# A change to a kernel

A Trainium2 kernel in raw Bass. Each change is traced through the code before it is run; then its result is given, and at the end why.

## The inputs

From the reference program:

~~~python
D_MODEL = 1024
BATCH = 1
SEQ = 512
DEPTH = 1
CHUNK = 64
CONV_CH = D_MODEL
CONV_WIDTH = 31
SG_WIDTH = D_MODEL
SG_HEADS = 8
SG_HEAD_DIM = SG_WIDTH // SG_HEADS
SG_BLOCK = 128
N_GROUPS = 4
EXPERTS_PER_GROUP = 8
N_EXPERTS = N_GROUPS * EXPERTS_PER_GROUP
TOP_K = 2
D_EXPERT = D_MODEL // 2
EXPERT_BLOCK = 256
IN_COLS = 2 * CONV_CH + 2 * SG_WIDTH + 2 * D_MODEL
EPS = 1e-6
N_HEADS_A = 8
HEAD_DIM_A = 64
N_IDX_HEADS = 16
IDX_DIM = 64
TOPK_MAX = 256
N_HEADS_B = 8
QK_NOPE_DIM = 64
QK_ROPE_DIM = 32
V_DIM_B = 64
Q_LORA = 384
KV_LORA = 256
D_MIX = N_HEADS_A * HEAD_DIM_A + N_HEADS_B * V_DIM_B
D_FF = 2816
ROPE_THETA = 10000.0
Q_BLOCK = 128
PROJ_SIZES = (
    N_HEADS_A * HEAD_DIM_A,
    HEAD_DIM_A,
    HEAD_DIM_A,
    N_IDX_HEADS * IDX_DIM,
    IDX_DIM,
    N_IDX_HEADS,
    Q_LORA,
    KV_LORA,
    QK_ROPE_DIM,
)
D_PROJ = sum(PROJ_SIZES)
_drawn_inputs = setup_inputs
def setup_inputs(seed=0):
    out = dict(first_inputs(seed))
    for name, value in second_inputs(seed + 1).items():
        if name != "x":
            out[name + "_2"] = value
    return out
def setup_inputs(seed=0):
    import zlib
    import numpy as np
    out = dict(_drawn_inputs(seed))
    spreads = {}
    factors = {'conv_ln_g': 2.897,
     'sg_ln_g': 3.708,
     'sg_ln_b': 3.307,
     'b_sg': 4.55,
     'b_router_group': 3.818,
     'b_router_expert': 4.312,
     'g_q_lat_2': 5.801,
     'g_kv_lat_2': 3.269,
     'g_ffn2_2': 3.158}
    for name, (base, spread) in spreads.items():
        noise = np.random.default_rng([zlib.crc32(name.encode()), seed]).standard_normal(out[name].shape)
        drawn = base * np.exp(spread * noise) if base else spread * noise
        out[name] = __import__('jax').numpy.asarray(drawn.astype(out[name].dtype))
    for name, factor in factors.items():
        out[name] = (out[name] * factor).astype(out[name].dtype)
    return out
~~~

## The kernel

This version passes the check below. Parts that the changes do not touch are left out, as marked.

~~~python
from contextlib import ExitStack
import numpy as np
import concourse.bass as bass
from concourse import mybir
P = 128
T = 512
TT = T // P
D = 1024
KT = D // P
EPS = 1e-6
CONV_W = 31
PAD = CONV_W - 1
# ... lines 13 to 17 left out
EXPERTS = GROUPS * PER_GROUP
D_EXP = 512
TOP = 2
CAP, CAP_BITS = 64, 6
PASSES = (TOP * T) // CAP + EXPERTS
# ... lines 23 to 30 left out
HA, HDA, HI, HB = 8, 64, 16, 8
# ... lines 32 to 39 left out
CK, CN = 2, 512
# ... lines 41 to 59 left out
K_ID, K_ONE, K_UP, K_RA, K_RB = 0, 128, 256, 384, 512
K_CB = 640
# ... lines 62 to 66 left out
K_N = K_CA + 4 * T
# ... lines 68 to 102 left out
def program(nc, A, out):
    with ExitStack() as ctx:
# ... lines 105 to 109 left out
        const = sb("const", K_N)
# ... lines 111 to 140 left out
        ident, ones = const[:, K_ID:K_ID + P], const[:, K_ONE:K_ONE + P]
# ... lines 142 to 164 left out
        AR = 25600
        with ExitStack() as c1:
            hhi_ = c1.enter_context(nc.sbuf_tensor("h_hi", [P, KT * T], F32R))
            hlo_ = c1.enter_context(nc.sbuf_tensor("h_lo", [P, KT * T], F32R))
            with nc.sbuf_tensor("arena1", [P, AR + 112], F32) as ar1:
                pass
            row_weight, small = ar1[:, AR:AR + PASSES + 4], ar1[:, AR + PASSES + 4:AR + 112]
# ... lines 172 to 186 left out
        with nc.sbuf_tensor("expert_input", [P, 2 * KT * T], F32) as hx_:
# ... lines 188 to 207 left out
        rows_tok = xT_[:, :].rearrange("p (t d) -> p t d", d=D)
# ... lines 209 to 220 left out
        y_tok = hx_[:, :].rearrange("p (t j d) -> p t j d", t=TT, j=TOP)
# ... lines 222 to 225 left out
        heT = [raw_[:, 1536 + b * 256:1792 + b * 256].rearrange("p (c m) -> p c m", m=P) for b in range(2)]
        y_row = [raw_[:, 2048 + b * 512:2560 + b * 512] for b in range(2)]
        psum = ctx.enter_context(nc.psum_tensor("psum", [P, 8, T], F32))
# ... lines 229 to 278 left out
        lo_r = sem("act_lo_ready")
# ... lines 280 to 292 left out
        def square(eng, src, gain=1.0):
            if cnt["sq_act"] >= 2:
                eng.wait_ge(sq_u, cnt["sq_act"] - 1)
            eng.activation(sq[:, cnt["sq_act"] % 2, :], src, ACT.Square, scale=gain).then_inc(sq_r, 1)
            cnt["sq_act"] += 1
        def squares(eng, src, tile_wait, n=KT, gain=None):
# ... lines 299 to 301 left out
        def sum_squares(eng, b, n=KT):
            for k in range(n):
                eng.wait_ge(sq_r, cnt["sq_pe"] + 1)
                eng.matmul(psum[:, b, :], ones, sq[:, cnt["sq_pe"] % 2, :], start=(k == 0),
                           stop=(k == n - 1)).then_inc(sq_u, 1)
                cnt["sq_pe"] += 1
        def root(eng, b, width=D):
            eng.wait_ge(sq_u, cnt["sq_act"])
            eng.activation(stat_std[:, :], psum[:, b, :], ACT.Sqrt, bias=eps_col, scale=1.0 / width).then_inc(std_r, 1)
        def inverse(eng):
# ... lines 312 to 317 stand in the diff
            else:
                group_read(eng, ROWS_G[stage] + half)
        def turn_half(eng, bt, half, ready=None):
            for t in range(TT):
                if ready is not None:
                    ready(t)
                for k in range(4 * half, 4 * half + 4):
                    mm = eng.transpose(psum[:, bt + k % 4, t * P:(t + 1) * P], rows_tok[:, t, k * P:(k + 1) * P], ident)
                    if t == TT - 1:
                        mm.then_inc(rows_t, 1)
        def turned_high(eng, n, bt, gain, ks):
            for k in ks:
                eng.wait_ge(rows_t, n * KT + k + 1)
                eng.activation(hhi[:, k, :], psum[:, bt + k % 4, :], ACT.Identity, scale=gain[:, k:k + 1]).then_inc(hi_r, 1)
        def turned_low(eng, n, bt, gain, ks):
            for k in ks:
                eng.wait_ge(hi_r, n * KT + k + 1)
                eng.scalar_tensor_tensor(out=hlo[:, k, :], in0=psum[:, bt + k % 4, :], scalar=gain[:, k:k + 1],
                                         in1=hhi[:, k, :].bitcast(F32), op0=ALU.mult, op1=ALU.subtract).then_inc(lo_r, 1)
# ... lines 337 to 340 left out
        def square_half(eng, stage, half, ts):
            for t in ts:
                rows_ready(eng, stage, half, t)
                square_row(eng, junk[:, :], rows_tok[:, t, half * HALF:half * HALF + HALF],
# ... lines 345 to 348 left out
        def root_of_halves(eng, means):
            eng.wait_ge(mean_r, means)
            eng.wait_ge(rsq_r, cnt["rsq"])
            for t in range(TT):
                eng.activation(stat(X_SQ, t), stat(R_B, t), ACT.Sqrt, bias=stat(R_SUM, t), scale=1.0 / D).then_inc(rroot_r, 1)
# ... lines 354 to 360 left out
        def spread(eng, n, bt):
            eng.wait_ge(diag_r, n)
            eng.matmul(psum[:, bt, :], ones, diag, start=True, stop=True).then_inc(bc_r, 1)
# ... lines 364 to 367 left out
        def first_group(eng, c0, g, n, ready, spread_at, ms=range(4)):
            bt = 4 * ((g + 1) % 2)
            group_read(eng, g - 2)
            for k in range(4):
                eng.wait_ge(lo_r, n * KT + max(2 if n == 4 else 4, 2 * k + 2))
# ... lines 373 to 378 left out
        def load_chunk(eng, c, slot, src, second=None, n2=0):
# ... lines 380 to 386 left out
        def split_hi(eng, c0, k, i=0, step=0, up=None, n=CN):
# ... lines 388 to 393 left out
            eng.activation(whi[:, (c0 + k) % SPLIT, :, 0:n], raw[:, slot, :, 0:n], ACT.Copy).then_inc(w_hi, 1)
        def split_lo(eng, c0, k, i=0, step=0, n=CN):
# ... lines 396 to 403 left out
        def mul_chunk(eng, c0, k, g, kts, xh, xl, first, last, i=0, step=0, ms=range(4)):
# ... lines 405 to 412 left out
        def mul_group(eng, c0, g, xh, xl, i=0, step=0):
# ... lines 414 to 454 left out
        def sp_block1(sp):
            sp.dma_start(const[:, 0:K_UP], A["consts"][:, 0:K_UP]).then_inc(consts_in, 16)
# ... lines 457 to 474 left out
            sp.dma_start(const[:, K_UP:K_N], A["consts"][:, K_UP:K_N]).then_inc(tables_in, 16)
# ... lines 476 to 486 left out
            for c in range(18, 48):
                load_in(c)
                if c in (20, 24, 28, 32):
                    r = c - 20
                    sp.wait_ge(pad_r, 3)
                    sp.dma_start(y_dram.rearrange("(p r) d -> p r d", p=P)[:, r:r + 4, :],
                                 junk[:, :].unsqueeze(1).to_broadcast([P, 4, HALF])).then_inc(moe["prepared"], 16)
# ... lines 494 to 513 left out
        def mul_rows(eng, c, g, kts, xh, xl, first, last):
# ... lines 515 to 517 left out
            for a, t in tiles_:
                f = slice(t * P, t * P + P)
                o, kt, end = bank(g, t), kts[a], last and a == CK - 1
# ... lines 521 to 526 left out
        def pe_block1(pe):
# ... lines 528 to 538 left out
            def turn_vectors():
                pe.wait_ge(vec_in, 16 * (len(at) + 1))
                pe.wait_ge(lo_r, KT)
# ... lines 542 to 555 left out
            def sum_spatial():
                pe.wait_ge(wsg_r, 2)
                for q in range(2):
                    mm = pe.matmul(psum[:, 2 + q, :], ones, wsgT[:, 4 * q:4 * q + 4, :].rearrange("p h q -> p (h q)"),
# ... lines 560 to 595 left out
            for g in range(N_IN):
# ... lines 597 to 602 left out
                if g == 8:
                    pe.wait_ge(rows_r, 4)
                if g == 9:
# ... lines 606 to 611 stand in the diff
                    mul_chunk(pe, C_IN + 4 * g, k, g, (2 * k, 2 * k + 1), hhi, hlo, k == 0, k == 3)
                    between(4 * g + k)
            for g in (G_SGO, G_SGO + 1):
# ... lines 615 to 617 left out
                for k in range(4):
                    if g == G_SGO:
                        pe.wait_ge(lo_r, KT + 2 * k + 2)
# ... lines 621 to 638 left out
            for g in (G_CVO, G_CVO + 1):
                group_read(pe, g - 2)
                pe.wait_ge(c_r, 4 if g == G_CVO else KT)
                for k in range(4):
                    if g == G_CVO:
                        pe.wait_ge(lo_r, 2 * KT + 2 * k + 2)
                    mul_chunk(pe, C_CVO + 4 * (g - G_CVO), k, g, (2 * k, 2 * k + 1), shi, slo, k == 0, k == 3)
            for g in (G_WO, G_WO + 1):
                group_read(pe, g - 2)
                for k in range(4):
                    if g == G_WO:
                        pe.wait_ge(lo_r, 3 * KT + 2 * k + 2)
# ... lines 651 to 663 left out
        def act_block1(act):
# ... lines 665 to 681 left out
            def first_taps(g):
                group_read(act, g)
                act.wait_ge(pad_r, 1)
                for c in (2 * g, 2 * g + 1):
                    act.activation(conv[:, c, :], a_pad[:, c, 0:T], ACT.Identity, bias=col("conv_b", c),
                                   scale=conv_w[:, c, 0:1]).then_inc(conv_0, 1)
# ... lines 688 to 699 left out
            def root_rows(n, sum_, dst):
                act.wait_ge(rsq_r, TT + n * TT)
                act.activation(stat(dst), stat(sum_), ACT.Sqrt, bias=eps_col, scale=1.0 / D).then_inc(rroot_r, 1)
            def norm_rows(rows, i, scale, off):
                t = i % TT
                act.wait_ge(rinv_r, TT + i // TT + 1)
                act.activation(rows[:, t, :], rows[:, t, :], ACT.Identity, bias=stat(off, t), scale=stat(scale, t)).then_inc(
                    rn_r, 1)
            def gate_high(hs):
                for h in hs:
                    act.wait_ge(s_r, h + 1)
                    act.activation(shi[:, h, :], u[:, h, :], ACT.Copy).then_inc(hi_r, 1)
            def mix_high(ks):
                for k in ks:
                    act.wait_ge(m_r, k + 1)
                    act.activation(hhi[:, k, :], ga[:, k, :], ACT.Copy).then_inc(hi_r, 1)
            def conv_act(k):
                act.wait_ge(rows_t, 2 * KT + k + 1)
                act.activation(conv[:, k, :], psum[:, k, :], ACT.Silu, bias=col("conv_ln_b", k),
                               scale=col("conv_ln_g", k)).then_inc(c_r, 1)
            def conv_high(k):
                act.wait_ge(c_r, k + 1)
                act.activation(shi[:, k, :], conv[:, k, :], ACT.Copy).then_inc(hi_r, 1)
            act.dma_start(mix_rows[0:KT, :], A["norm_mix_g"].rearrange("o (k p) -> (o k) p", p=P)).then_inc(mixg_in, 16)
            act.wait_ge(eps_r, 1)
            for t in range(TT):
                act.wait_ge(rsq_r, t + 1)
                act.activation(stat(X_INV, t), stat(X_SQ, t), ACT.Sqrt, bias=eps_col, scale=1.0 / D).then_inc(rroot_r, 1)
                act.wait_ge(rinv_r, t + 1)
                act.activation(xn_tok[:, t, :], x_tok[:, t, :], ACT.Identity, scale=stat(X_INV, t)).then_inc(rn_r, 1)
            split_hi(act, C_IN, 0, up=0)
            act.wait_ge(vec_r, 1)
            for k in range(KT):
                act.wait_ge(rows_t, k + 1)
                act.activation(hhi[:, k, :], psum[:, k, :], ACT.Identity, scale=mix_gain[:, k:k + 1]).then_inc(hi_r, 1)
# ... lines 735 to 785 left out
            for k in range(4):
                act.wait_ge(rows_t, 3 * KT + k + 1)
                act.activation(xt_part[k], psum[:, k, :], ACT.Copy).then_inc(xt_a, 1)
            for t in range(TT):
                x1_ready(act, 0, t)
                act.wait_ge(rsq_r, 3 * TT + t)
                if t == 0:
                    act.wait_ge(moe["prepared"], 64)
                act.activation(junk[:, :], x1_tok[:, t, 0:HALF], ACT.Square, accum_out=stat(R_A, t)).then_inc(rsq_r, 1)
        def dve_block1(dve):
            dve.wait_ge(vec_t, 1)
            dve.tensor_copy(mix_gain[:, :], psum[:, 7, 0:KT]).then_inc(vec_r, 1)
            def x_square(t):
                dve.wait_ge(x_in[t], 16)
                dve.tensor_tensor_reduce(out=x_squares[:, t, :], in0=x_tok[:, t, :], in1=x_tok[:, t, :], op0=ALU.mult,
                                         op1=ALU.add, scale=1.0, scalar=0.0, accum_out=stat(X_SQ, t)).then_inc(rsq_r, 1)
# ... lines 802 to 810 left out
            for k in range(KT):
                dve.wait_ge(hi_r, k + 1)
                dve.scalar_tensor_tensor(out=hlo[:, k, :], in0=psum[:, k, :], scalar=mix_gain[:, k:k + 1],
                                         in1=hhi[:, k, :].bitcast(F32), op0=ALU.mult, op1=ALU.subtract).then_inc(lo_r, 1)
# ... lines 815 to 824 left out
            done = [0]
            def convolve(n):
                for i in range(done[0], min(done[0] + n, KT * (CONV_W - 1))):
                    pair, r = i // (2 * (CONV_W - 1)), i % (2 * (CONV_W - 1))
# ... lines 829 to 855 left out
            def gate_low(hs):
                for h in hs:
                    dve.wait_ge(hi_r, KT + h + 1)
                    dve.tensor_tensor(slo[:, h, :], u[:, h, :], shi[:, h, :].bitcast(F32), ALU.subtract).then_inc(lo_r, 1)
            def conv_low(k):
                dve.wait_ge(hi_r, 2 * KT + k + 1)
                dve.tensor_tensor(slo[:, k, :], conv[:, k, :], shi[:, k, :].bitcast(F32), ALU.subtract).then_inc(lo_r, 1)
            def mix_low(ks):
                for k in ks:
                    dve.wait_ge(hi_r, 3 * KT + k + 1)
                    dve.tensor_tensor(hlo[:, k, :], ga[:, k, :], hhi[:, k, :].bitcast(F32), ALU.subtract).then_inc(lo_r, 1)
# ... lines 867 to 942 left out
        def residual_rows(dve, stage, half, used, scale=None, ts=range(TT)):
            g = ROWS_G[stage] + half
            for t in ts:
# ... lines 946 to 949 left out
                rows = rows_tok[:, t, half * HALF:half * HALF + HALF]
                if scale is None:
                    ins = dve.tensor_tensor(rows, bank(g, t), rows, ALU.add)
                else:
                    ins = dve.scalar_tensor_tensor(out=rows, in0=bank(g, t), scalar=scale, in1=rows, op0=ALU.mult,
                                                   op1=ALU.add)
# ... lines 956 to 962 stand in the diff
        w_gu2 = [sem(f"moe_gate_up_in_rest{b}") for b in range(WSLOTS)]
        w_dn = [sem(f"moe_down_in{b}") for b in range(WSLOTS)]
        y_in = [sem(f"expert_rows_in{t}") for t in range(TT)]
# ... lines 966 to 970 left out
        def scratch(*dims):
            n = int(np.prod(dims))
# ... lines 973 to 982 left out
        g_max, g_sel, g_w, v1, v2, i1, i2, den = (scratch(TT, 1) for _ in range(8))
# ... lines 984 to 988 left out
        hot = [scratch(TT, EXPERTS) for _ in range(TOP)]
        hots, place = scratch(TT, EXPERTS), scratch(TT, EXPERTS)
        w_tok = [scratch(TT, 1) for _ in range(TOP)]
        pos_f = scratch(TT, TOP)
        n_tok, n_pass, p_end, p_base = (scratch(EXPERTS) for _ in range(4))
# ... lines 994 to 1003 left out
        def iota(n):
            return const[:, K_IOTA:K_IOTA + n]
        def last_pair(eng):
            return eng.value_load(sched[0:1, S_LAST:S_LAST + 1], min_val=EXPERTS - 3, max_val=PASSES - 3) + 1
        def expert_rows(name, e, k):
            src = A[name].rearrange("o e (h p k) n -> (o e) p h k n", p=P, k=k)
            return src[e] if isinstance(e, int) else src[bass.ds(e, 1)].rearrange("o p h k n -> p (o h) k n")
# ... lines 1011 to 1027 left out
        def sp_moe(sp):
# ... lines 1029 to 1031 left out
            sp.wait_ge(lo_r, 4 * KT)
# ... lines 1033 to 1042 left out
            sp.wait_ge(moe["tables"], 2)
            sp.dma_start(junk[:, :], A["consts"][:, K_I2:K_ALL]).then_inc(moe["prepared"], 16)
            def reload(e, b, before):
                end = sp.value_load(before, min_val=0, max_val=PASSES)
                sp.wait_ge(moe["gu"], end + 1)
                load_gate_up(sp, e, b)
                sp.wait_ge(moe["pass"], end + 1)
                load_down(sp, e, b)
            with sp.Fori(1, EXPERTS // WSLOTS) as i:
                for b in range(WSLOTS):
                    reload(i * WSLOTS + b, b, sched[0:1, bass.ds(S_END + WSLOTS * i - WSLOTS + b, 1)])
            for e in range(EXPERTS // WSLOTS * WSLOTS, EXPERTS):
                reload(e, e % WSLOTS, sched[0:1, S_END + e - WSLOTS:S_END + e - WSLOTS + 1])
            sp.wait_ge(moe["done"], 1)
# ... lines 1057 to 1059 left out
        def load_rows(sp, t):
            sp.dma_start(y_tok[:, t, :, :].rearrange("p j d -> p (j d)"),
                         y_dram[2 * TOP * P * t:2 * TOP * P * (t + 1), :].rearrange(
                             "(p r) d -> p (r d)", r=2 * TOP)).then_inc(y_in[t], 16)
# ... lines 1064 to 1076 left out
        def pe_moe(pe):
            pe.wait_ge(xt_a, 4)
            for t in range(TT):
                x1_ready(pe, 1, t)
                for k in range(4, KT):
                    mm = pe.transpose(psum[:, k - 3, t * P:(t + 1) * P], x1_tok[:, t, k * P:(k + 1) * P], ident)
                    if t == TT - 1:
# ... lines 1084 to 1089 stand in the diff
            for t in range(1, TT):
                n = (TT - t) * EXPERTS
# ... lines 1092 to 1097 stand in the diff
                    "p f n -> p (f n)"), start=(a == 0), stop=(a == NA - 1))
            mm.then_inc(moe["table"], 1)
            def turn(n, b):
                pe.wait_ge(gathered[b], 16 * (n // 2 + 1) if isinstance(n, int) else n * 8 + (16 - 8 * b))
# ... lines 1102 to 1105 left out
                mm.then_inc(moe["x_t"], 1)
            def gate_up(n, b, w, halfway, turns):
# ... lines 1108 to 1116 left out
                mm.then_inc(moe["gu"], 1)
            def down(n, b, w):
                for k in range(4):
                    for q in range(2):
                        mm = pe.matmul(psum[q * CAP:(q + 1) * CAP, 6 + b, :],
                                       heT[b][:, k % 2, (k // 2) * CAP:(k // 2 + 1) * CAP],
                                       wd[w][:, k, q * T:(q + 1) * T], start=(k == 0), stop=(k == 3))
                mm.then_inc(moe["pass"], 1)
            def turns_of(n):
                return pe.value_load(sched[0:1, n:n + 1] if isinstance(n, int) else sched[0:1, bass.ds(S_TURN + n, 1)],
                                     min_val=0, max_val=EXPERTS // WSLOTS)
            def slot_of(n):
                return pe.value_load(sched[0:1, S_SLOT + n:S_SLOT + n + 1] if isinstance(n, int)
                                     else sched[0:1, bass.ds(S_SLOT + n, 1)], min_val=0, max_val=WSLOTS - 1)
            def first_half(n, b, halfway):
                turns, slot = turns_of(n), slot_of(n)
                def gate_up_of(w):
                    pe.wait_ge(w_gu[w], turns * 32 + 32)
                    gate_up(n, b, w, halfway, turns)
                pe.wait_ge(moe["x"], n + 1)
                with pe.If(slot < 1):
                    gate_up_of(0)
                with pe.Else():
                    with pe.If(slot < 2):
                        gate_up_of(1)
                    with pe.Else():
                        gate_up_of(2)
            def turn_h(n, b):
                pe.wait_ge(moe["prod"], n + 1)
                for c in range(2):
                    mm = pe.transpose(psum[:, 4 + b, c * P:(c + 1) * P],
                                      h_sg[b].rearrange("p (i c) -> p c i", c=2)[:, c, :], ident)
                mm.then_inc(moe["h_t"], 1)
            def second_half(n, b):
                turns, slot = turns_of(n), slot_of(n)
                def down_of(w):
                    pe.wait_ge(w_dn[w], turns * 16 + 16)
                    down(n, b, w)
                pe.wait_ge(moe["h"], n + 1)
                if not isinstance(n, int) or n >= 2:
                    pe.wait_ge(moe["y"], n - 1)
                with pe.If(slot < 1):
                    down_of(0)
                with pe.Else():
                    with pe.If(slot < 2):
                        down_of(1)
                    with pe.Else():
                        down_of(2)
            def two(i):
                for b in range(2):
                    n = 2 * i + b
                    first_half(n + 1, 1 - b, lambda: turn_h(n, b))
                    turn(n + 2, b)
# ... lines 1170 to 1175 stand in the diff
            first_half(0, 0, None)
            two(0)
            total = pe.value_load(sched[0:1, S_END + EXPERTS - 1:S_END + EXPERTS], min_val=EXPERTS, max_val=PASSES)
            with pe.Fori(1, PASSES // 2) as i:
# ... lines 1180 to 1185 stand in the diff
                    mm = pe.matmul(psum[:, (4 + 2 * t) % 8 + q, :], hot_of[b][half, t * P:t * P + P], y_row[b][half, :],
# ... lines 1187 to 1202 stand in the diff
            for t in range(1, TT):
                place(t, 1)
        def act_moe(act):
# ... lines 1206 to 1209 left out
            for k in (4, 6):
                act.wait_ge(rows_t, 3 * KT + k + 1)
                act.wait_ge(lg_u, k - 3)
                act.activation(xt_part[k % 4], psum[:, k - 3, :], ACT.Copy).then_inc(xt_a, 1)
            act.wait_ge(mean_r, 3)
            act.activation(stat(R_SUM), stat(R_SUM), ACT.Sqrt, bias=eps_col, scale=1.0 / D).then_inc(rroot_r, 1)
            act.wait_ge(moe["scale"], 1)
            for t in range(TT):
                act.activation(h_tok[:, t, :], x1_tok[:, t, :], ACT.Identity, scale=token_scale[:, t, :]).then_inc(
# ... lines 1219 to 1221 left out
            def pass2(n, b):
                act.wait_ge(moe["gu"], n + 2)
                if not isinstance(n, int) or n >= 2:
                    act.wait_ge(moe["h_t"], n - 1)
                act.activation(h_sg[b], psum[:, 2 + b, 0:256], ACT.Silu).then_inc(moe["act"], 1)
            def two(i):
                for b in range(2):
                    pass2(2 * i + b + 1, 1 - b)
            pass2(0, 0)
            act.wait_ge(moe["tables"], 2)
            two(0)
            total = act.value_load(sched[0:1, S_END + EXPERTS - 1:S_END + EXPERTS], min_val=EXPERTS, max_val=PASSES)
# ... lines 1234 to 1240 stand in the diff
            dve.wait_ge(w_lo, C_WO + 8)
            for j in range(TOP):
                dve.tensor_scalar(choice[:, :, j:j + 1], const[:, K_TOK:K_TOK + TT].unsqueeze(2), float(TOP), j - BIG,
# ... lines 1244 to 1255 left out
            dve.reciprocal(token_scale.rearrange("p t o -> p (t o)"), stat(R_SUM)).then_inc(moe["scale"], 1)
# ... lines 1257 to 1270 left out
            dve.wait_ge(moe["scale"], 1)
# ... lines 1272 to 1281 left out
            for j, i_ in enumerate((i1, i2)):
                link(dve.scalar_tensor_tensor(out=i_, in0=g_sel, scalar=float(PER_GROUP), in1=i_, op0=ALU.mult,
                                              op1=ALU.add))
                link(dve.tensor_tensor(hot[j], ids.unsqueeze(1).to_broadcast([P, TT, EXPERTS]), bc(i_, EXPERTS),
                                       ALU.is_equal))
            dve.tensor_tensor(hots, hot[0], hot[1], ALU.add).then_inc(moe["onehot"], 1)
# ... lines 1288 to 1335 left out
            dve.tensor_scalar(gather_row[:, :], e_int[:, 0:NPS], 2.0, half, ALU.mult, ALU.add).then_inc(moe["tables"], 1)
            link(dve.tensor_scalar(scatter_row[:, :], scatter_row[:, :], 2.0, half, ALU.mult, ALU.add))
            link(dve.tensor_copy(row_weight[:, :], slots[:, 1, :]))
            link(dve.tensor_scalar(e_of, e_of, float(EXPERTS - 1), None, ALU.min))
            dve.wait_ge(moe["tables"], 1)
# ... lines 1341 to 1348 left out
            dve.tensor_copy(sched[:, S_END:S_END + EXPERTS], p_end).then_inc(moe["tables"], 1)
            dve.wait_ge(moe["tables"], 2)
            gain_bc = row_gain[:, :].rearrange("p (c h) -> p c h", h=2).unsqueeze(3).to_broadcast([P, 4, 2, CAP])
            def rows_in(n, b):
                dve.wait_ge(moe["x_t"], n + 1)
# ... lines 1354 to 1356 left out
            def product(n, b):
                dve.wait_ge(moe["act"], n + 1)
                dve.tensor_tensor(h_sg[b], h_sg[b], psum[:, 2 + b, 256:512], ALU.mult).then_inc(moe["prod"], 1)
            def h_in(n, b):
                dve.wait_ge(moe["h_t"], n + 1)
                dve.tensor_copy(heT[b], psum[:, 4 + b, 0:256].rearrange("p (c m) -> p c m", m=P)).then_inc(moe["h"], 1)
            def weighted(n, b):
                dve.wait_ge(moe["pass"], n + 2)
                if not isinstance(n, int) or n >= 2:
                    dve.wait_ge(scattered[b], (n - b) * 8)
                w = row_weight[:, n:n + 1] if isinstance(n, int) else row_weight[:, bass.ds(n, 1)]
                dve.tensor_scalar(y_row[b], psum[:, 6 + b, :], w, None, ALU.mult).then_inc(moe["y"], 1)
            def pass_(n, b):
                h_in(n, b)
                product(n + 1, 1 - b)
                rows_in(n + 2, b)
                weighted(n, b)
# ... lines 1374 to 1379 left out
            with dve.Fori(1, PASSES // 2) as i:
                with dve.If(i * 2 + 2 < total):
                    for b in range(2):
# ... lines 1383 to 1408 stand in the diff
                                  ALU.add).then_inc(moe["sums"], 1)
                return
            for q in range(2):
                cols = slice(q * T, q * T + T)
                dve.tensor_tensor(rows_tok[:, t, cols], psum[:, b + q, :], rows_tok[:, t, cols], ALU.add).then_inc(
                    moe["sums"], 1)
        def pool_moe(pool):
            pool.wait_ge(lg_u, KT)
            pool.memset(ar1[:, 24576:25600], 0.0).then_inc(idx_r, 1)
            pool.wait_ge(moe["tables"], 1)
            pool.wait_ge(moe["h_dram"], 16 * TT)
            def gather(n, b):
                if not isinstance(n, int) or n >= 2:
                    pool.wait_ge(moe["x_t"], n - 1)
                g = gather_row[:, n:n + 1] if isinstance(n, int) else gather_row[:, bass.ds(n, 1)]
# ... lines 1424 to 1426 left out
                pool.sem_inc(moe["begun"], 1)
                pool.indirect_dma_start(xg[b], None, h_dram[:, :], bass.IndirectOffsetOnAxis(ap=g_cur[b][:, 0:1], axis=0),
                                        bounds_check=2 * T - 1, oob_is_err=False).then_inc(gathered[b], 16)
            def scatter(n, b):
                s = scatter_row[:, n:n + 1] if isinstance(n, int) else scatter_row[:, bass.ds(n, 1)]
                if not isinstance(n, int) or n >= 2:
                    pool.wait_ge(scattered[b], (n - b) * 8)
# ... lines 1434 to 1436 left out
                pool.sem_inc(moe["begun"], 1)
                pool.indirect_dma_start(y_dram[:, :], bass.IndirectOffsetOnAxis(ap=s_cur[b][:, 0:1], axis=0), y_row[b], None,
                                        bounds_check=2 * TOP * T - 1, oob_is_err=False).then_inc(scattered[b], 16)
            pool.wait_ge(moe["prepared"], 64)
# ... lines 1441 to 1443 left out
            pool.wait_ge(moe["tables"], 2)
# ... lines 1445 to 1448 left out
            two(0)
            total = pool.value_load(sched[0:1, S_END + EXPERTS - 1:S_END + EXPERTS], min_val=EXPERTS, max_val=PASSES)
            with pool.Fori(1, PASSES // 2) as i:
# ... lines 1452 to 1457 stand in the diff
                pool.wait_ge(idx_r, 2 * n + 5 + 2 * b)
                pool.sem_inc(moe["begun"], 1)
# ... lines 1460 to 1473 stand in the diff
        fscaled_r = sem("ffn_gate_scaled")
        fprod_r = sem("ffn_products_scaled")
        diag = ar3[:, 24576:25088]
        row_junk = ar3[:, 8192:9216]
        over_root = stat_std[:, :].unsqueeze(1).to_broadcast([P, 2, T])
        def sp_ffn(sp, j):
# ... lines 1480 to 1482 left out
            H = CN // 2
            def load_group(g, i=0, ks=range(4)):
                c = (g + 2 * i) * H
                cols = slice(c, c + H) if isinstance(c, int) else bass.ds(c, H)
                for k in ks:
                    load_chunk(sp, C_UP[j] + 4 * g + k + 8 * i, (C_UP[j] + k) % RAW, gate[:, 2 * k:2 * k + 2, cols],
                               up[:, 2 * k:2 * k + 2, cols])
            if j == 0:
                sp.wait_ge(moe["drained"], 1)
                load_group(0, ks=(0,))
                sp.wait_ge(moe["drained"], 2)
                load_group(0, ks=(1,))
                sp.wait_ge(moe["spread"], TT)
                load_group(0, ks=(2, 3))
                load_group(1)
            with sp.Fori(1 - j, N_UP // 2) as i:
                for g in range(2):
# ... lines 1500 to 1505 left out
                half, kp = n // N_UP, n % N_UP
                load_chunk(sp, C_DN[j] + n, (C_DN[j] + n) % RAW,
                           down[:, 2 * kp:2 * kp + 2, half * CN:half * CN + CN])
# ... lines 1509 to 1514 stand in the diff
                first_group(pe, C_UP[j], G_UP[j], 4, second_halves, 3)
            else:
                first_group(pe, C_UP[j], G_UP[j], 6, lambda: group_read(pe, G_MO + 1), 2)
# ... lines 1518 to 1528 left out
        def act_ffn(act, j):
# ... lines 1530 to 1538 left out
            if j == 0:
                for t in range(TT):
# ... lines 1541 to 1543 left out
                    act.wait_ge(moe["sums"], t + 1 if t < TT - 1 else TT + 1)
                    square_row(act, row_junk, rows_tok[:, t, :], stat(X_SQ, t))
                group(0, ks=(1,))
                act.wait_ge(rsq_r, cnt["rsq"])
                act.activation(stat(X_INV), stat(X_SQ), ACT.Sqrt, bias=eps_col, scale=1.0 / D).then_inc(rroot_r, 1)
                group(0, ks=(2,))
                turned_high(act, 4, 4, both_gains, range(4, KT))
                for t in range(TT):
# ... lines 1552 to 1554 left out
                    square_row(act, row_junk, rows_tok[:, t, :], stat(V_SQ, t))
                act.wait_ge(rsq_r, cnt["rsq"])
                act.activation(stat(V_INV), stat(V_SQ), ACT.Sqrt, bias=eps_col, scale=1.0 / D).then_inc(rroot_r, 1)
# ... lines 1558 to 1580 left out
        def dve_ffn(dve, j):
# ... lines 1582 to 1592 left out
            def pair(g, i):
                kt = 2 * g + 4 * i
                return slice(kt, kt + 2) if isinstance(kt, int) else bass.ds(kt, 2)
            def products_hi(g, i=0):
                dve.wait_ge(evac[g % 2], seen(G_UP[j] + g) + i)
                dve.tensor_scalar(ahi[:, pair(g, i), :], gated[:, g % 2, :, :], 1.0, None, ALU.mult).then_inc(fhi_r, 1)
            def products_lo(g, i=0):
                dve.wait_ge(fhi_r, N_UP * j + g + 1 + 2 * i)
                dve.tensor_tensor(alo[:, pair(g, i), :], gated[:, g % 2, :, :], ahi[:, pair(g, i), :].bitcast(F32),
                                  ALU.subtract).then_inc(flo_r, 1)
            def group(g, i=0, step=0):
# ... lines 1604 to 1607 left out
                    if k == 1:
                        scaled(g - 1, i)
                    if k == 2:
                        products(g - 1, i)
# ... lines 1612 to 1621 stand in the diff
                turned_low(dve, 4, 4, both_gains, range(4))
                split_lo(dve, C_UP[j], 1)
                dve.wait_ge(rroot_r, TT + 4)
                dlink(dve, dve.reciprocal(stat(X_INV), stat(X_INV)))
# ... lines 1626 to 1629 left out
                for t in range(TT):
                    if t == 2:
                        split_lo(dve, C_UP[j], 3)
                    dve.scalar_tensor_tensor(out=rows_tok[:, t, :], in0=rows_tok[:, t, :], scalar=stat(X_INV, t),
# ... lines 1634 to 1701 left out
        HQ = NOPE + ROPE
# ... lines 1703 to 1735 left out
        def sp_mix(sp):
            wv = A["w_in_2"].rearrange("o (k p) n -> p (o k) n", p=P)
            def cols(k, dst, src, n, s):
# ... lines 1739 to 1823 left out
        def pe_mix(pe):
# ... lines 1825 to 1899 left out
            for q in range(HB // 2):
                for k in range(3):
                    mm = pe.matmul(psum[:, q, :], w_uq[:, k, q * P:q * P + P], mixb[:, CQ + k, :], start=(k == 0),
                                   stop=(k == 2))
                mm.then_inc(mx["nope"], 1)
                if q < 2:
# ... lines 1906 to 1914 stand in the diff
                if 5 <= u < len(units) + 5:
                    turn_p(pe, u - 5)
                if u >= 7 and u % 2 == 1:
# ... lines 1918 to 1928 left out
        def act_mix(act):
# ... lines 1930 to 1942 left out
            def rows_of_kv():
                act.wait_ge(mx["kv_t"], 1)
                kv_ps = psum[:, 7, :].rearrange("p (t f) -> p t f", f=P)
                act.activation(kv_tok, kv_ps, ACT.Copy).then_inc(mx["kv_tok"], 1)
                act.activation(wi_tok, kv_ps[:, :, HQ:HQ + HI], ACT.Copy, scale=float(HI * 64) ** -0.5).then_inc(
# ... lines 1948 to 1960 left out
            def root_latents():
                act.wait_ge(rsq_r, cnt["rsq"])
                for n, width in enumerate((QL, KVL)):
                    act.wait_ge(sq_u, n + 1)
                    act.activation(lat_root[n], psum[:, n, :], ACT.Sqrt, bias=eps_col, scale=1.0 / width).then_inc(std_r, 1)
# ... lines 1966 to 1980 left out
            for h in range(HB):
                act.wait_ge(mx["nope"], h // 2 + 1)
                half = slice(h % 2 * NOPE, h % 2 * NOPE + NOPE)
                act.activation(kB[0:NOPE, h, :], psum[half, h // 2, :], ACT.Copy).then_inc(mx["nope_in"], 1)
            for t in range(TT):
                act.wait_ge(mx["v"], t + 1)
                act.activation(vB[:, t, :], psum[:, t, :], ACT.Copy).then_inc(mx["v_in"], 1)
            for r in range(2):
                act.wait_ge(mx["q"], r + 1)
                act.activation(q_rope[:, r, :], psum[:, 4 + r, :], ACT.Copy).then_inc(mx["q_raw"], 1)
            for h in range(HB):
                act.wait_ge(mx["nope"], (HB + h) // 2 + 1)
                half = slice(h % 2 * NOPE, h % 2 * NOPE + NOPE)
                act.activation(qB[0:NOPE, h, :], psum[half, h // 2, :], ACT.Copy).then_inc(mx["nope_in"], 1)
            def exp(u):
                b = units[u][2]
                act.wait_ge(at_["max"], u + 1)
                act.activation(p_buf[u % NP][:, 0:P * (b + 1)], p_buf[u % NP][:, 0:P * (b + 1)], ACT.Exp,
                               bias=neg_max[:, u % NP:u % NP + 1], scale=-1.0, accum_out=p_sum[:, u % NP:u % NP + 1]).then_inc(
                    at_["exp"], 1)
            def divide(u):
                act.wait_ge(at_["inverse"], u + 1)
                part = p_buf[u % NP][:, 0:P * (units[u][2] + 1)]
                act.activation(part, part, ACT.Identity, scale=p_inv[:, u % NP:u % NP + 1]).then_inc(at_["p_act"], 1)
            def p_t(u):
# ... lines 2006 to 2009 left out
                act.activation(pT_buf[u % NT][:, 0:P * (b + 1)], psum[:, 2 + u % 2, 0:P * (b + 1)], ACT.Copy).then_inc(
                    at_["p_t_in"], 1)
            def high(n):
                act.wait_ge(at_["out"], part_done[n])
                act.activation(ohi[:, out_tile(n), :], psum[:, 4 + n % 4, :], ACT.Copy).then_inc(mx["hi"], 1)
# ... lines 2015 to 2030 left out
        def dve_mix(dve):
# ... lines 2032 to 2100 left out
            done = 0
# ... lines 2102 to 2148 left out
            def softmax_in(u):
                kind, h, b = units[u]
                S = P * (b + 1)
                if kind == "B":
                    bias, scale = const[:, K_CB + 384 - P * b:K_CB + 512], float(HQ) ** -0.5
                else:
                    bias, scale = triangle if b == 0 else sc[b], float(HDA) ** -0.5
# ... lines 2156 to 2230 left out
        def act_last(act):
# ... lines 2232 to 2234 left out
            for t in range(TT):
                square_half(act, 3, 1, (t,))
                act.wait_ge(rsq_r, cnt["rsq"])
                act.activation(stat(X_SQ, t), stat(R_B, t), ACT.Sqrt, bias=stat(R_SUM, t), scale=1.0 / D).then_inc(rroot_r, 1)
# ... lines 2239 to 2254 left out
        def _(sp):
# ... lines 2256 to 2261 left out
        def _(pool):
# ... lines 2263 to 2266 left out
        def _(pe):
# ... lines 2268 to 2273 left out
        def _(act):
# ... lines 2275 to 2280 left out
        def _(dve):
# ... lines 2282 to 2308 left out
~~~

## The check

Each version is built for the chip and then run in the instruction-level simulator with its race detector on. The run must end, and the outputs must be finite and agree with the reference within bounds. A version can fail by a data race, a semaphore race, a deadlock, NaN or inf, wrong values, a read of memory that it has not written, or a refusal by the build. The simulator fills memory that was never written with NaN and refuses most reads of bytes that still belong to an earlier tile. The race detector takes semaphore waits and drains, with what follows from them, as order. Queue order serves between TensorE's matmuls and transposes, except in the row-tile case below; on another engine it does not order a compute instruction's write after an earlier compute instruction's read, whatever the distance. It also counts as data races, when nothing orders them, two engines on one PSUM bank and 32-partition quadrant, reads included; two matmuls from different row tiles of one tiling mode into one bank and quadrant; and two Pool instructions in which different Q7 cores both read or both write the same 16 partitions, the cores being counted from each operand's start partition. A wait on an engine's compute instruction covers its earlier compute instructions. Most reads of SBUF or PSUM bytes last written under another tensor's name are refused, padding included.

## Change 1, to the kernel above

~~~diff
--- before.py
+++ after.py
@@ -312,6 +312,9 @@
             cnt["inverse"] += 1
             eng.wait_ge(std_r, cnt["inverse"])
             dlink(eng, eng.reciprocal(stat_std[:, :], stat_std[:, :]))
+        def hold_clock(eng, b, n, cols=256):
+            for _ in range(n):
+                eng.matmul(psum[:, b, 0:cols], ones, const[:, 0:cols], start=True, stop=True)
         def rows_ready(eng, stage, half, t):
             if t < TT - 1:
                 eng.wait_ge(x1_r, (TT - 1) * (2 * stage + half) + t + 1)
@@ -606,6 +609,9 @@
                     pe.wait_ge(s_r, 4)
                 if g == 10:
                     pe.wait_ge(s_r, 8)
+                if g == 0:
+                    pe.wait_ge(lo_r, 1)
+                    hold_clock(pe, 0, 2)
                 for k in range(4):
                     if g == 0:
                         pe.wait_ge(lo_r, max(4, 2 * k + 2))
@@ -956,7 +962,7 @@
                 ins.then_inc(x1_r if t < TT - 1 else evac[g % 2], 1)
         moe = {n: sem("moe_" + n) for n in (
             "h_tok", "h_dram", "scale", "exp_in", "exp", "onehot", "rank", "pos", "table",
-            "tables", "x_t", "x", "gu", "act", "prod", "h_t", "h", "y", "pass", "done", "begun", "sums", "drained", "pair", "prepared", "end", "spread")}
+            "tables", "x_t", "x", "gu", "act", "prod", "h_t", "h", "y", "pass", "done", "begun", "sums", "drained", "pair", "prepared", "hot", "spread")}
         gathered = [sem(f"moe_gathered{b}") for b in range(2)]
         scattered = [sem(f"moe_scattered{b}") for b in range(2)]
         w_gu = [sem(f"moe_gate_up_in{b}") for b in range(WSLOTS)]
@@ -1084,6 +1090,7 @@
                         mm.then_inc(rows_t, 1)
             for k in range(4, KT):
                 logits_part(pe, k)
+            hold_clock(pe, 7, 8)
             pe.wait_ge(moe["onehot"], 1)
             every = hots.rearrange("p t e -> p (t e)")
             pe.matmul(psum[:, 1, 0:P], const[:, K_UP:K_UP + P], every, start=True, stop=False)
@@ -1092,6 +1099,7 @@
                 pe.matmul(psum[:, 1, P - n:P], ones, every[:, 0:n], start=False, stop=False)
             mm = pe.matmul(psum[:, 1, P:2 * P], ones, every, start=False, stop=True)
             mm.then_inc(moe["rank"], 1)
+            hold_clock(pe, 7, 13)
             pe.wait_ge(moe["pos"], 1)
             for a in range(NA):
                 mm = pe.matmul(psum[:, 1, 256:256 + 2 * NPS], slot_hot[:, a, :], held[:, a, :, :].rearrange(
@@ -1170,6 +1178,7 @@
                     second_half(n, b)
             pe.sem_inc(moe["pass"], 1)
             pe.sem_inc(moe["gu"], 1)
+            hold_clock(pe, 7, 13)
             turn(0, 0)
             pe.wait_ge(moe["tables"], 2)
             turn(1, 1)
@@ -1180,6 +1189,11 @@
                 with pe.If(i * 2 + 2 < total):
                     two(i)
             n = last_pair(pe)
+            hold_clock(pe, 5, 9)
+            first_half(n + 1, 1, lambda: turn_h(n, 0))
+            second_half(n, 0)
+            turn_h(n + 1, 1)
+            second_half(n + 1, 1)
             def place(t, b):
                 for q in range(2):
                     half = slice(q * CAP, q * CAP + CAP)
@@ -1187,16 +1201,10 @@
                                    start=(b == 0), stop=(b == 1))
                 if b == 1:
                     mm.then_inc(moe["spread"], 1)
-            turn_h(n, 0)
-            second_half(n, 0)
-            first_half(n + 1, 1, None)
-            pe.wait_ge(moe["end"], 2)
+            pe.wait_ge(moe["hot"], 2)
             pe.wait_ge(moe["y"], n + 1)
-            place(2, 0)
-            turn_h(n + 1, 1)
-            place(3, 0)
-            second_half(n + 1, 1)
-            place(0, 0)
+            for t in (2, 3, 0):
+                place(t, 0)
             pe.wait_ge(moe["y"], n + 2)
             place(0, 1)
             place(1, 0)
@@ -1234,7 +1242,19 @@
             with act.Fori(1, PASSES // 2) as i:
                 with act.If(i * 2 + 2 < total):
                     two(i)
-            pass2(last_pair(act) + 1, 1)
+            n = last_pair(act)
+            pass2(n + 1, 1)
+            def weighted(m, b):
+                act.wait_ge(moe["pass"], m + 2)
+                act.wait_ge(scattered[b], n * 8)
+                act.activation(y_row[b], psum[:, 6 + b, :], ACT.Copy, scale=row_weight[:, bass.ds(m, 1)]).then_inc(moe["y"], 1)
+            act.wait_ge(moe["y"], n)
+            weighted(n, 0)
+            act.wait_ge(moe["h_t"], n + 2)
+            act.activation(heT[1], psum[:, 5, 0:256].rearrange("p (c m) -> p c m", m=P), ACT.Copy).then_inc(moe["h"], 1)
+            weighted(n + 1, 1)
+            act.wait_ge(moe["y"], n + 2)
+            act.sem_inc(moe["drained"], 1)
         def dve_moe(dve):
             dve.wait_ge(tables_in, 48)
             dve.tensor_tensor(both_gains, gain_of("norm_final_g"), gain_of("g_ffn1_2"), ALU.mult).then_inc(gain_r, 1)
@@ -1383,26 +1403,18 @@
                         pass_(2 * i + b, b)
             n = last_pair(dve)
             h_in(n, 0)
-            weighted(n, 0)
             product(n + 1, 1)
             dve.sem_inc(moe["drained"], 1)
-            h_in(n + 1, 1)
-            sum_rows(dve, 0)
-            sum_rows(dve, 1)
-            weighted(n + 1, 1)
-            dve.wait_ge(moe["y"], n + 2)
-            dve.sem_inc(moe["drained"], 1)
+            for t in range(TT - 1):
+                sum_rows(dve, t)
         def sum_rows(dve, t):
             dve.wait_ge(y_in[t], 16)
             dve.tensor_tensor(rows_tok[:, t, :], y_tok[:, t, 0, :], rows_tok[:, t, :], ALU.add).then_inc(moe["pair"], 1)
             dve.wait_ge(moe["pair"], 2 * t + 1)
             dve.tensor_tensor(rows_tok[:, t, :], y_tok[:, t, 1, :], rows_tok[:, t, :], ALU.add).then_inc(moe["pair"], 1)
-        def add_pair(dve, t):
-            dve.wait_ge(moe["end"], t + 1)
-            dve.tensor_tensor(rows_tok[:, t, :], y_tok[:, t, 0, :], rows_tok[:, t, :], ALU.add).then_inc(moe["pair"], 1)
         def sum_last(dve, t):
             dve.wait_ge(moe["spread"], t + 1)
-            dve.wait_ge(moe["pair"], 2 * t + 2 if t < 2 else t + 3)
+            dve.wait_ge(moe["pair"], 2 * t + 2)
             b = (4 + 2 * t) % 8
             if t < TT - 1:
                 dve.tensor_tensor(rows_tok[:, t, :], psum[:, b:b + 2, :].rearrange("p b n -> p (b n)"), rows_tok[:, t, :],
@@ -1452,6 +1464,10 @@
                 with pool.If(i * 2 + 2 < total):
                     two(i)
             n = last_pair(pool)
+            for b in range(2):
+                pool.wait_ge(scattered[b], n * 8)
+                pool.wait_ge(gathered[b], n * 8 + (32 - 16 * b))
+            pool.sem_inc(moe["done"], 1)
             pool.wait_ge(moe["prepared"], 80)
             for b in range(2):
                 pool.tensor_copy(token_col[:, b:b + 1], gather_row[:, bass.ds(n + b, 1)]).then_inc(idx_r, 1)
@@ -1460,14 +1476,7 @@
                 pool.tensor_scalar(hot_of[b], junk[:, :], const[:, K_HALF:K_HALF + 1], token_col[:, b:b + 1], ALU.add,
                                    ALU.is_equal).then_inc(idx_r, 1)
             pool.wait_ge(idx_r, 2 * n + 8)
-            pool.sem_inc(moe["end"], 2)
-            for b in range(2):
-                pool.wait_ge(scattered[b], n * 8)
-                pool.wait_ge(gathered[b], n * 8 + (32 - 16 * b))
-            pool.sem_inc(moe["done"], 1)
-            for t in (2, 3):
-                pool.wait_ge(y_in[t], 16)
-                pool.tensor_tensor(y_tok[:, t, 0, :], y_tok[:, t, 0, :], y_tok[:, t, 1, :], ALU.add).then_inc(moe["end"], 1)
+            pool.sem_inc(moe["hot"], 2)
         fgate_r = sem("ffn_gate_ready")
         fhi_r = sem("ffn_hi_ready")
         flo_r = sem("ffn_lo_ready")
@@ -1509,6 +1518,7 @@
         def pe_ffn(pe, j):
             if j == 0:
                 turn_half(pe, 4, 0, lambda t: pe.wait_ge(moe["sums"], max(t + 1, 2)))
+                hold_clock(pe, 0, 4)
                 def second_halves():
                     pe.wait_ge(lo_r, 4 * KT + 4)
                     pe.wait_ge(moe["sums"], TT + 1)
@@ -1612,10 +1622,9 @@
                 products_hi(g - 1, i)
                 products_lo(g - 1, i)
             if j == 0:
-                add_pair(dve, 2)
                 sum_last(dve, 0)
                 sum_last(dve, 1)
-                add_pair(dve, 3)
+                sum_rows(dve, 3)
                 sum_last(dve, 2)
                 split_lo(dve, C_UP[j], 0)
                 sum_last(dve, 3)
@@ -1906,9 +1915,12 @@
                     pe.wait_ge(mx["q_raw"], q + 1)
                     pe.wait_ge(mx["q_in"], 32)
                     pe.matmul(psum[:, 6 + q, :], q_turn, q_rope[:, q, :], start=True, stop=True).then_inc(mx["q_rot"], 1)
+            hold_clock(pe, 4, 3)
             for u in range(len(units) + 6):
                 if u < NB:
                     scores(pe, u)
+                    if 1 <= u < 5:
+                        hold_clock(pe, 3, 1)
                 elif u < len(units) and u % 2 == 0:
                     scores(pe, u)
                     scores(pe, u + 1)
~~~

### Trace

1. The hunks in order.
 - A helper `hold_clock(eng, b, n, cols)`: matmuls of `ones` by `const[:, 0:cols]` into bank b, no increment.
 - `pe_block1` g == 0: a wait `lo_r >= 1`, two holds on bank 0.
 - `moe["end"]` becomes `moe["hot"]`.
 - `pe_moe`: holds on bank 7 (8, 13, 13) and bank 5 (9); the last pair is reordered and places 2, 3, 0 follow it.
 - `act_moe`: last-pair weighting (`y_row`, `y`), the heT[1] copy (`h`), and one increment of `drained`.
 - `dve_moe`: those jobs leave, one `drained` increment stays, `sum_rows` runs for t = 0..2, `add_pair` goes, `sum_last` waits on `pair` only.
 - `pool_moe`: `done` moves earlier, `hot` += 2, the Pool adds go.
 - `pe_ffn`: four holds on bank 0. `dve_ffn`: `sum_rows(dve, 3)`.
 - `pe_mix`: three holds on bank 4, and one on bank 3 after scores 1..4.

2. Holds, operands. `const[:, 0:256]` covers `K_ID` and `K_ONE`, below `K_UP`, written by the first `consts_in` DMA. The PE already used `ident` from it for the x transposes. SBUF operands and a 256-column PSUM output are legal for TensorE.

3. Hold at g == 0. Bank 0 held transposed tile k = 0. ACT reads it into `hhi` (`hi_r` 1), and DVE reads it after `hi_r >= 1` into `hlo` (`lo_r` 1). `pe.wait_ge(lo_r, 1)` therefore follows both readers, and the first real matmul starts with `k == 0`. Closed.

4. Bank 7 in `pe_moe`. Printed users before the passes: residual rows of the preceding group, covered by `x1_ready(pe, 1, t)` for t = 3; later `down` with b = 1 and start=True. The logits bank is in left-out lines and is not guessed. No printed reader collides.

5. Bank 5, nine holds. Its last content is `turn_h(n - 1, 1)`, copied by DVE `h_in(n - 1, 1)`, which raises `h` to n. The PE's last `second_half(n - 1, 1)` waits `h >= n`. The copy is over before the holds.

6. The last pair, PE side, counted.
 - `first_half(n + 1, 1, ...)` waits `x >= n + 2`; DVE `rows_in(n + 1, 1)` in its last `pass_` supplies it. Its turn_h(n, 0) waits `prod >= n + 1`, also supplied there.
 - `gu` reaches n + 3, and ACT `pass2(n + 1, 1)` raises `act` to n + 2.
 - DVE `h_in(n, 0)` raises `h` to n + 1, then `product(n + 1, 1)` raises `prod` to n + 2.
 - `second_half(n, 0)` waits `h >= n + 1` and `y >= n - 1`; `pass` becomes n + 2.
 - turn_h(n + 1, 1) raises `h_t` to n + 2; ACT copies bank 5 to heT[1], `h` = n + 2; `second_half(n + 1, 1)` waits that and `y >= n`.

 No cycle: ACT's `weighted(n, 0)` needs only `pass >= n + 2`.

7. Is ACT's increment of `h` ordered after DVE's? ACT waits `h_t >= n + 2`, the PE issues that turn after its wait `h >= n + 1`, and only DVE supplies those n + 1. Ordered. For `y`, DVE gives n; `act.wait_ge(moe["y"], n)` stands before ACT's first addition. Ordered too.

8. WAR on the moved writes. heT[1]: `down(n - 1, 1)` precedes turn_h(n + 1, 1) on the PE, and the wait on that turn covers it. `y_row[b]`: `act.wait_ge(scattered[b], n * 8)` equals the DVE form `(n - b) * 8` for both m = n and m = n + 1. `row_weight` was written before `tables` reached 2, for which ACT waited.

9. Places. t = 2 uses banks 0, 1; t = 3 banks 2, 3; t = 0 banks 4, 5; t = 1 banks 6, 7. By then `prod >= n + 2` and `h >= n + 2` were met, so banks 2 to 5 are read out; banks 6, 7 are entered after `y >= n + 2`. `hot_of` is guarded by `hot >= 2`, raised after `idx_r >= 2n + 8`. Closed.

10. Sums. `sum_rows` 0..2 leaves `pair` at 6, and `sum_rows(3)` takes it to 8. `sum_last(t)` waits 2t + 2: 2, 4, 6, 8, all reached earlier in DVE order. The bank 0 holds in `pe_ffn` follow `sums >= 4`, after `sum_last(2)` read banks 0, 1. Closed.

11. `drained`. Before, DVE made both increments, in one queue. Now DVE makes one after `product(n + 1, 1)`: `dve.sem_inc(moe["drained"], 1)`, and ACT makes the other after `act.wait_ge(moe["y"], n + 2)`. SP does `sp.wait_ge(moe["drained"], 1)`, loads chunk 0, then waits 2. Can ACT's increment come first? ACT's chain is `prod` n + 2, turn_h(n + 1, 1), `h_t`, heT, down, `pass` n + 3, `y` n + 2. That chain hangs on the completion of `product`, whose own increment is `prod`. The DVE `sem_inc` is a separate, later instruction.

12. Does anything ACT waits for lie after that `sem_inc`? The next DVE work is `sum_rows`, whose `pair` increments are awaited by DVE alone, and `sums` come in the next block. ACT's waits before its increment are `gu`, `pass`, `scattered`, `y`, `h_t`: none follows it. A wait on `product` does not cover a `sem_inc` that DVE issues after it. Hence SP's wait for 1 can formally be met by either engine's increment.

13. Is the data harmed? If ACT's came first, xg would be free anyway, so the load would be safe. In time DVE's comes much earlier. The fault is in the semaphore order, not in the values.

14. `pe_mix` holds. Bank 4 was `q_rope` r = 0, guarded by `pe.wait_ge(mx["q_raw"], q + 1)`. Bank 3 held the query part q = 3, which ACT reads into `qB` for heads 6, 7; whether `scores` waits `nope_in` that far is in left-out lines. This stays a possible bank conflict, unproven.

15. Weighing. The counts, banks and values close everywhere they are printed. Two doubts remain: bank 3 against unseen waits, and `drained`, raised by two engines with no order between them while SP waits at 1. The second stands on printed lines on every schedule and comes earlier in the run. The forecast is a semaphore race on `moe["drained"]`.

Verdict before the run: it fails with a semaphore race (chance of passing: 30 in 100).

### Result

The version failed with a semaphore race.

~~~text
SemaphoreRace: Activation (I-8553) increments semaphore 182:moe_drained from 1 to 2 and is not ordered after SP (I-436)'s wait for it >= 1, which can be met by DVE (I-10799) (incremented it to 1) and also by this update: on hardware the wait may pass after either.
~~~

## Trying a fix

Steps 11 and 12 found it: the Activation increment is `act.sem_inc(moe["drained"], 1)`, the DVE one follows `product(n + 1, 1)`, and SP's is the wait for 1. The repair must order ACT's increment after DVE's; a wait on `drained` itself covers the sequencer instruction.

~~~diff
--- before.py
+++ after.py
@@ -1255,4 +1255,5 @@
             weighted(n + 1, 1)
             act.wait_ge(moe["y"], n + 2)
+            act.wait_ge(moe["drained"], 1)
             act.sem_inc(moe["drained"], 1)
         def dve_moe(dve):
~~~

Only DVE can meet ACT's new wait, so ACT's increment follows the one that SP's wait for 1 counts, and the total stays 2. DVE's increment follows `h_in` and `product`, which need nothing ACT does after its new wait, so no cycle appears. A later fault may still be hidden: the bank 3 holds in `pe_mix` rest on waits in left-out lines. That doubt is the main risk to a likely pass. Chance of passing: 80 in 100.

The patched version passed the check.

The run confirms that ACT's `act.wait_ge(moe["drained"], 1)` removes the race and that no other fault was hidden behind it in the simulator; the patched version was not run on a chip. The patch removes the reported race by a real wait, keeps the whole change and gives up only ACT's freedom to signal before DVE. The sentence that the repair must order ACT's increment after DVE's was too strict: a semaphore of ACT's own for SP's second wait would also do (not run).

## Why change 1 failed

The check's semaphore-race rule decides the case: an increment that can meet a wait for at least a count in place of one that the wait counted must be ordered after that wait, or after the increments it counted. Before the change both increments stood in DVE's queue, and that protected the same two SP waits.

The printed code points to the checker alone: if ACT's increment came first, `product` would already be complete, along with all that ACT's own chain needs, and the wait for 2 still needs both increments (not run). So the patch settles an order that the check asks for and that, on the printed lines, the data did not need.

The trace in hindsight. Steps 11 and 12 decided it, and they hold. The recount agrees: `pass` n + 3, `h` n + 2, `y` n + 2, `pair` 8, and `scattered` at `n * 8` for both b.

Step 13's "xg would be free anyway" takes xg for what the load overwrites, and the `raw` slot layout that would show this is not printed; ACT's chain past `product` carries its conclusion without it. Step 1 is wrong that `sum_last` waits on `pair` only: its wait on `spread` stays. Step 6 is wrong that `weighted(n, 0)` needs only `pass`: it also waits for `scattered`, as step 8 counts. Neither changes the forecast. Steps 4 and 14 rested partly on left-out lines. The other doubt of step 15, the holds on bank 3 in `pe_mix`, also stands in the patched version, which passed, so the check finds no bank conflict there.

To carry over. When a job moves to another engine along with its semaphore increment, check whether another engine still increments that semaphore and whether each lower wait, or the increments it counts, is ordered before the moved increment; a dependence on the instruction before a separate `sem_inc` does not order that `sem_inc`.
